# A change to a kernel

A Trainium2 kernel in raw Bass. Each change is traced through the code before it is run; then its result is given, and at the end why.

## The inputs

From the reference program:

~~~python
D_MODEL = 1024
BATCH = 1
SEQ = 512
DEPTH = 2
N_HEADS = D_MODEL // 128
HEAD_DIM = 64
ATTN_W = N_HEADS * 2 * HEAD_DIM
CONV_CH = D_MODEL
CONV_K = 31
D_FF = ((8 * D_MODEL // 3 + 255) // 256) * 256
NUM_BUCKETS = 32
MAX_DISTANCE = 128
Q_BLOCK = 128
N_BRANCH = 2
MIX_IN = 3 * ATTN_W + 2 * CONV_CH + N_BRANCH * D_MODEL
N_MOD = 9
EPS = 1e-6
kernel_name = "hybrid_diffattn_conformer_conv_macaron_adaln"
_drawn_inputs = setup_inputs
def setup_inputs(seed: int = 0) -> dict:
    key = jax.random.key(seed)
    ks = jax.random.split(key, 32)
    def nrm(k, shape, scale):
        return jax.random.normal(k, shape, jnp.float32) * scale
    def gain(k, shape):
        return 1.0 + 0.05 * jax.random.normal(k, shape, jnp.float32)
    L, D = DEPTH, D_MODEL
    return {
        "x": nrm(ks[0], (BATCH, SEQ, D), 1.0),
        "c": nrm(ks[1], (BATCH, D), 1.0),
        "ffn1_norm": gain(ks[2], (L, D)),
        "ffn1_w_in": nrm(ks[3], (L, D, 2 * D_FF), D ** -0.5),
        "ffn1_w_out": nrm(ks[4], (L, D_FF, D), D_FF ** -0.5),
        "mix_norm": gain(ks[5], (L, D)),
        "w_mix_in": nrm(ks[6], (L, D, MIX_IN), D ** -0.5),
        "lambda_q1": nrm(ks[7], (L, HEAD_DIM), 0.1),
        "lambda_k1": nrm(ks[8], (L, HEAD_DIM), 0.1),
        "lambda_q2": nrm(ks[9], (L, HEAD_DIM), 0.1),
        "lambda_k2": nrm(ks[10], (L, HEAD_DIM), 0.1),
        "subln_gain": gain(ks[11], (L, 2 * HEAD_DIM)),
        "w_attn_branch": nrm(ks[12], (L, ATTN_W, D), ATTN_W ** -0.5),
        "conv_dw": nrm(ks[13], (L, CONV_K, CONV_CH), CONV_K ** -0.5),
        "conv_dw_bias": nrm(ks[14], (L, CONV_CH), 0.02),
        "conv_ln_gain": gain(ks[15], (L, CONV_CH)),
        "conv_ln_bias": nrm(ks[16], (L, CONV_CH), 0.02),
        "w_conv_branch": nrm(ks[17], (L, CONV_CH, D), CONV_CH ** -0.5),
        "w_mix_out": nrm(ks[18], (L, D, D), D ** -0.5),
        "ffn2_norm": gain(ks[19], (L, D)),
        "ffn2_w_in": nrm(ks[20], (L, D, 2 * D_FF), D ** -0.5),
        "ffn2_w_out": nrm(ks[21], (L, D_FF, D), D_FF ** -0.5),
        "ada_w": nrm(ks[22], (L, D, N_MOD * D), 0.5 * D ** -0.5),
        "ada_b": nrm(ks[23], (L, N_MOD * D), 0.02),
        "rel_bias": nrm(ks[24], (N_HEADS, NUM_BUCKETS), 0.5),
        "final_norm": gain(ks[25], (D,)),
    }
def setup_inputs(seed=0):
    import zlib
    import numpy as np
    out = dict(_drawn_inputs(seed))
    spreads = {}
    factors = {'ffn1_norm': 5.051,
     'mix_norm': 4.316,
     'lambda_q1': 5.259,
     'lambda_k1': 59.56,
     'lambda_q2': 8.0,
     'lambda_k2': 8.0,
     'subln_gain': 6.356,
     'conv_dw_bias': 8.0,
     'conv_ln_gain': 6.245,
     'conv_ln_bias': 28.801,
     'ffn2_norm': 5.474}
    for name, (base, spread) in spreads.items():
        noise = np.random.default_rng([zlib.crc32(name.encode()), seed]).standard_normal(out[name].shape)
        drawn = base * np.exp(spread * noise) if base else spread * noise
        out[name] = __import__('jax').numpy.asarray(drawn.astype(out[name].dtype))
    for name, factor in factors.items():
        out[name] = (out[name] * factor).astype(out[name].dtype)
    return out
~~~

## The kernel

This version passes the check below. Parts that the changes do not touch are left out, as marked.

~~~python
import math
from contextlib import ExitStack
import numpy as np
import concourse.bass as bass
from concourse import mybir
from concourse.bass import ds
F32 = mybir.dt.float32
F32R = mybir.dt.float32r
ACT = mybir.ActivationFunctionType
ALU = mybir.AluOpType
P = 128
D = 1024
TOK = 512
DEPTH = 2
HEADS = D // 128
HD = 64
CK = 31
# ... lines 18 to 23 left out
KT = D // P
FT = FF // P
QB = TOK // P
# ... lines 27 to 34 left out
ROWS_MAX = 4
# ... lines 36 to 38 left out
PH_USES = dict(ffn1_in=FT, ffn1_out=KT // 2, mix=3 * HEADS, gb=KT // 2, ab=KT // 2, brb=KT // 2, mo=KT // 2, ffn2_in=FT, ffn2_out=KT // 2)
def starts(sizes):
    out, at = {}, 0
# ... lines 42 to 46 left out
USE0, USES = starts(PH_USES)
AUXN = 3 + HEADS + 2
AUX_NORM = (0, 1, AUXN - 1)
# ... lines 50 to 53 left out
UNITS = 3 * KT + HEADS + KT
UNIT_NORM = (0, KT, UNITS - KT)
UNIT_HEAD, UNIT_LN = 2 * KT, 2 * KT + HEADS
ZERO_FFN1, ZERO_CONV, ZERO_LN, ZERO_MO, ZERO_FFN2, ZEROS = 1, 2, 3, 4, 5, 5
LN_MEAN, LN_VAR = 2, 4
SPLIT_AFTER = (1, 3)
LN_UNITS = {4: (0, 1), 5: (2, 3), 6: (4, 5, 6), 7: (7,)}
PC_NORM = (0, 8, 16)
# ... lines 62 to 67 stand in the diff
    n = np.maximum(dist, 0)
    exact = BUCKETS // 2
    nf = np.maximum(n, 1).astype(np.float32)
# ... lines 71 to 79 left out
def build(nc, a, onehot, out):
    ctx = ExitStack()
    names = {}
    def sem(name):
        if name not in names:
            names[name] = ctx.enter_context(nc.semaphore(name))
        return names[name]
    place = [(nc.sbuf_base + 31) // 32 * 32]
    def at(name, shape, dt, offset=None):
        size = int(np.prod(shape[1:])) * 4
        if offset is None:
            offset = place[0]
            place[0] += (size + 31) // 32 * 32
        assert offset + size <= nc.sbuf_usable_end - 64, name
        return nc.alloc_sbuf_tensor_at(name, shape, dt, offset=offset)
    KB = 1024
    X = at("x_res", [P, KT, TOK], F32)
    h0 = place[0]
    HHI = at("h_hi", [P, KT, TOK], F32R)
    HLO = at("h_lo", [P, KT, TOK], F32R)
    r0 = place[0]
    place[0] += 96 * KB
    raw = [at(f"w_raw{s}", [P, 8, P], F32) for s in range(2)]
    whi = [at(f"w_hi{s}", [P, 8, P], F32R) for s in range(2)]
    wlo = [at(f"w_lo{s}", [P, 8, P], F32R) for s in range(2)]
    SQ = at("squares", [P, TOK], F32)
    SSUM = at("running_sum", [P, TOK], F32)
    RSTD = at("rstd", [P, TOK], F32)
    T = [at(f"scaled{i}", [P, TOK], F32) for i in range(2)]
    F = [at(f"full{i}", [P, TOK], F32) for i in range(2)]
    raw_at = place[0]
    ada_raw = [at(f"ada_raw{i}", [P, D], F32, None if i < 2 else r0 + 2 * FT * TOK * 4 + (i - 2) * 4 * KB)
               for i in range(4)]
    acc0 = place[0]
    ACC = at("ada_acc", [P, D], F32)
    mr0 = place[0]
    MR = at("mod_rows", [P, TOK], F32)
    ACCH = at("ada_acc_hi", [P, D], F32R, raw_at)
    ACCL = at("ada_acc_lo", [P, D], F32R, raw_at + 4 * KB)
    SELR = at("row_select_r", [P, 64 + ROWS_MAX - 1], F32R)
    SEL = at("row_select", [P, 64 + ROWS_MAX - 1], F32)
    BT = at("bias_tile", [P, TOK], F32)
    ident = at("ident", [P, P], F32)
    invd = at("inv_d", [P, P], F32)
    PT = at("params", [P, DEPTH * PC], F32)
    PT2 = at("params2", [P, 2 * KT], F32)
    CA = at("c_act", [P, KT], F32)
# ... lines 127 to 132 stand in the diff
    spare = at("spare", [P, 1], F32)
    eps = at("eps", [P, 1], F32)
    root_warm = at("root_warm", [P, 1], F32)
# ... lines 136 to 145 left out
    AOHI = at("ao_hi", [P, KT, TOK], F32R, r0)
    AOLO = at("ao_lo", [P, KT, TOK], F32R, r0 + 16 * KB)
# ... lines 148 to 153 left out
    QT = at("q_t", [P, TOK], F32, ph)
    KTT = at("k_t", [P, TOK], F32, ph + 2 * KB)
    VT = at("v_t", [P, TOK], F32, ph + 4 * KB)
    OT = at("o_t", [P, TOK], F32, mr0)
    V = at("v", [P, QB, P], F32, ph + 6 * KB)
    WT = at("weights_t", [P, QB, TOK], F32, ph + 8 * KB)
    GB = at("gate_b", [P, KT, TOK], F32, ph)
    CLO = at("conv_lo", [P, KT, TOK], F32R, ph + 16 * KB)
    PR = [[at(f"probs{par}_{m}", [P, (3 + par) * P], F32, ph + 16 * KB + par * 3 * KB + m * (3 + par) * 512)
# ... lines 163 to 165 left out
    CAB = [at(f"conv_part{i}", [P, TOK], F32, z0 + 2176 + 2 * KB * i) for i in range(2)]
    ADA0 = at("ada_first", [P, KT, 2 * D], F32, r0)
    XS = at("x_rows", [P, QB, D], F32, r0 + 64 * KB)
    s0 = r0 + 80 * KB
    PV = [at(f"param_rows{l}", [P, P], F32, s0 + 512 * l) for l in range(DEPTH)]
    PV2 = at("param_rows2", [P, P], F32, s0 + 1024)
    OH = at("onehot_sb", [P, TOK + P], F32, s0 + 1536)
    TBR = at("table_rows", [P, BUCKETS], F32, s0 + 4096)
# ... lines 174 to 180 stand in the diff
    bank = [ctx.enter_context(nc.psum_tensor(f"bank{i}", [P, TOK], F32)) for i in range(8)]
    G = bank[0:2]
    S = bank[2:4]
    TP = bank[4:6]
    O = bank[6]
    AUX = bank[7]
    ROW_BANKS = ((O, AUX), (TP[1], TP[0]))
# ... lines 188 to 193 left out
    AOHI2, AOLO2, CW2 = flat(AOHI), flat(AOLO), flat(CW)
# ... lines 195 to 202 left out
    w_ada = a["ada_w"].rearrange("l (k p) f -> p (l k) f", p=P)
# ... lines 204 to 207 left out
    w_used = [sem(f"w_used{s}") for s in range(2)]
    acc_read = [sem(f"acc_read{b}") for b in range(2)]
    @block.sync
    def _(sp):
        def slab(pair, slot, src, n=8):
# ... lines 213 to 226 left out
        for l in range(DEPTH):
            pair = l * PAIRS
# ... lines 229 to 248 left out
        for half in range(2):
            for t in range(QB):
                sp.wait_ge(sem("y_ready"), (half + 1) * KT // 2)
                c0 = half * (D // 2)
                sp.dma_start(out[0, t * P:(t + 1) * P, c0:c0 + D // 2], YO[:, t, c0:c0 + D // 2]).then_inc(sem("y_out"), 16)
        sp.wait_ge(sem("y_out"), 16 * 2 * QB)
# ... lines 255 to 257 left out
    def _(pool):
        pool.memset(ident[:, :], 0.0).then_inc(sem("ident0"), 1)
        pool.memset(invd[:, :], 1.0 / D).then_inc(sem("consts"), 1)
        pool.memset(eps[:, :], EPS).then_inc(sem("consts"), 1)
        pool.memset(SEL[:, :], 0.0).then_inc(sem("sel0"), 1)
        pool.wait_ge(sem("sel0"), 1)
        pool.memset(SEL[:, ROWS_MAX - 1:ROWS_MAX], 1.0).then_inc(sem("consts"), 1)
# ... lines 265 to 272 stand in the diff
                    pool.wait_ge(sem("mod_summed"), seq + 1)
                else:
# ... lines 275 to 281 stand in the diff
            with pool.Fori(0, CHUNKS_IN[0]) as g:
                ada_chunk(l, g + 2, l * NMOD + g)
            with pool.Fori(0, CHUNKS_OUT) as g:
                ada_chunk(l, g + (2 + CHUNKS_IN[0]), l * NMOD + CHUNK_SEQ["ffn1_out"] + g)
            if l + 1 < DEPTH:
                with pool.Fori(0, CHUNKS_IN[1]) as g:
                    pool.wait_ge(acc_read[1], l * USES + USE0["mo"])
# ... lines 289 to 292 left out
    def _(act):
        def w_hi_part(pair, slot, n=8):
            act.wait_ge(w_raw[slot], (pair + 1) * 16)
            act.wait_ge(w_used[slot], pair)
            act.activation(whi[slot][:, 0:n, :], raw[slot][:, 0:n, :], ACT.Copy).then_inc(w_hi[slot], 1)
        def root(aux, unit, scale=1.0):
# ... lines 299 to 302 left out
        def unit_split(u, b, first, hi, func, scale, bias):
            act.wait_ge(sem("unit_t"), u + 1)
            act.wait_ge(sem("unit_lo"), u if first else u - 1)
            act.activation(F[b][:, :], T[b][:, :], func, bias=bias, scale=scale).then_inc(sem("unit_f"), 1)
            act.activation(hi, T[b][:, :], func, bias=bias, scale=scale).then_inc(sem("unit_hi"), 1)
# ... lines 308 to 310 left out
        def norm_units(l, k, pair):
            root(l * AUXN + AUX_NORM[k], l * UNITS + UNIT_NORM[k])
            for j in range(KT):
# ... lines 314 to 317 left out
                if j in SPLIT_AFTER:
                    w_hi_part(pair + 1, SPLIT_AFTER.index(j))
        def plain_hi(n, j):
            act.wait_ge(sem("ac_ready"), n + 1)
            act.activation(tile(HHI2, j), tile(X2, j), ACT.Copy, scale=AC[:, n % 3, ds(j, 1)]).then_inc(sem("plain_hi"), 1)
        def square_x(bank_use, t, n8, j):
            act.wait_ge(acc_read[t], bank_use + 1)
            act.wait_ge(sem("ssum_add"), n8 + j)
# ... lines 326 to 352 stand in the diff
            if h == len(BR):
                act.wait_ge(sem("br_again"), 16)
            act.activation(BR[h % len(BR)][:, 0:TOK], ROW_BANKS[h % 2][0][:, :], ACT.Copy).then_inc(sem("br_part"), 1)
            act.activation(BR[h % len(BR)][:, TOK:TOK + P], ROW_BANKS[h % 2][1][:, 0:P], ACT.Copy).then_inc(sem("br_copied"), 1)
            act.wait_ge(sem("br_copied"), h + 1)
            act.wait_ge(sem("br_part"), h + 1)
# ... lines 359 to 372 stand in the diff
            act.dma_start(BT[:, :], src).then_inc(sem("bt_in"), 16)
        load_bias_tile(0)
        for l in range(DEPTH):
            for w in range(2):
                n_in, n_out = f"ffn{w + 1}_in", f"ffn{w + 1}_out"
                norm_units(l, 2 * w, l * PAIRS + PAIR0[n_in])
                act.wait_ge(sem("first_gate"), l * 2 + w + 1)
                act.activation(T[0][:, :], F[1][:, :], ACT.Tanh, scale=0.5).then_inc(sem("g_tanh"), 1)
                act.wait_ge(sem("first_s"), l * 2 + w + 1)
                act.activation(SHI[:, 0, :], F[0][:, :], ACT.Copy).then_inc(sem("s_hi"), 1)
                with act.Fori(1, FT) as i:
                    p = l * PAIRS + PAIR0[n_in] + i
                    u = l * USES + USE0[n_in] + i
                    w_hi_part(p + 1, 0)
                    act.wait_ge(acc_read[0], u)
                    act.activation(T[0][:, :], G[0][:, :], ACT.Tanh, scale=0.5).then_inc(sem("g_tanh"), 1)
                    w_hi_part(p + 1, 1)
                    act.wait_ge(acc_read[1], u + 1)
                    act.activation(tile(SHI2, i), F[0][:, :], ACT.Copy).then_inc(sem("s_hi"), 1)
# ... lines 392 to 398 stand in the diff
                            plain_hi(l * 3 + 1 + 2 * w, i * 2 + m // 3)
                if w == 1:
                    continue
                norm_units(l, 1, l * PAIRS + PAIR0["mix"])
                def weights(i, hh):
                    act.wait_ge(sem("t_ready"), hh * 4 + (QB - i))
                    act.activation(WT[:, 0:i + 1, i * P:(i + 1) * P],
                                   TP[i % 2][:, 0:(i + 1) * P].rearrange("p (j t) -> p j t", t=P),
                                   ACT.Copy).then_inc(sem("wt_ready"), 1)
                def head_output(hh):
                    act.wait_ge(sem("o_ready"), hh + 1)
                    act.activation(OT[:, :], O[:, :], ACT.Copy).then_inc(sem("o_copied"), 1)
                    act.activation(SQ[:, :], O[:, :], ACT.Square).then_inc(sem("o_read"), 1)
                def mix(h, first):
# ... lines 413 to 415 left out
                    def exps(i):
                        par, si, n = i % 2, hh * 4 + (QB - 1 - i), (i + 1) * P
                        for m in range(2):
                            act.wait_ge(sem("max_done"), si * 2 + (m + 1))
                            act.activation(PR[par][m][:, 0:n], PR[par][m][:, 0:n], ACT.Exp, bias=nmx[:, par, m:m + 1],
                                           scale=-1.0, accum_out=rsum[:, par, m:m + 1]).then_inc(sem("exp_done"), 1)
                    def first_map(i):
                        par, si, n = i % 2, hh * 4 + (QB - 1 - i), (i + 1) * P
                        act.wait_ge(sem("inv_ready"), si + 1)
                        act.activation(PR[par][0][:, 0:n], PR[par][0][:, 0:n], ACT.Copy,
                                       scale=rinv[:, par, 0:1]).then_inc(sem("first_scaled"), 1)
# ... lines 427 to 467 left out
                for j in range(KT):
# ... lines 469 to 479 left out
                    if j < KT // 2:
                        act.activation(GB[:, 2 * j + 1, :], G[1][:, :], ACT.Tanh, scale=0.5).then_inc(acc_read[1], 1)
                    if j == 0:
                        unit_hi(l * UNITS + UNIT_HEAD + HEADS - 1, 0, AOHI[:, HEADS - 1, :])
                    if j == LN_MEAN:
                        act.wait_ge(sem("aux_ready"), l * AUXN + AUX_MEAN + 1)
                        act.activation(F[1][:, :], AUX[:, :], ACT.Copy).then_inc(sem("aux_read"), 1)
                    if j in (LN_MEAN, LN_MEAN + 1):
                        for n in range(4 * (j - LN_MEAN), 4 * (j - LN_MEAN) + 4):
                            act.wait_ge(sem("xc_ready"), l * KT + n + 1)
                            act.wait_ge(sem("lnadd"), l * KT + n)
                            act.activation(SQ[:, :], C[:, n, :], ACT.Square).then_inc(sem("lnsq"), 1)
                    if j == LN_VAR:
                        root(l * AUXN + AUX_VAR, l * UNITS + UNIT_LN)
                    for n in LN_UNITS.get(j, ()):
                        unit_split(l * UNITS + UNIT_LN + n, n % 2, n == 0, CHI[:, n, :], ACT.Silu,
                                   PT[:, ds(l * PC + PC_LNG + n, 1)], PT[:, ds(l * PC + PC_LNB + n, 1)])
                with act.Fori(0, KT // 2) as i:
                    for t in range(2):
                        w_hi_part(l * PAIRS + PAIR0["brb"] + i + 1, t)
                        act.wait_ge(sem("merged"), l * KT + i * 2 + (t + 1))
# ... lines 501 to 507 stand in the diff
        for j in range(KT):
            act.wait_ge(sem("yt_ready"), j + 1)
            act.activation(YO[:, :, j * P:(j + 1) * P], TP[j % 2][:, :].rearrange("p (t c) -> p t c", c=P), ACT.Copy)\
# ... lines 511 to 513 left out
    def _(dve):
        def w_lo_part(pair, slot, n=8):
            dve.wait_ge(w_hi[slot], pair + 1)
            dve.tensor_tensor(wlo[slot][:, 0:n, :], raw[slot][:, 0:n, :], whi[slot][:, 0:n, :].bitcast(F32),
                              ALU.subtract).then_inc(w_lo[slot], 1)
        def clear_sum():
            dve.memset(SSUM[:, :], 0.0).then_inc(sem("ssum_clear"), 1)
# ... lines 521 to 533 left out
        def unit_lo(u, b, lo, hi, shift=None):
# ... lines 535 to 561 left out
        def shift_columns(l, k):
            n = l * 3 + k
            sh = MODC[:, l * (NMOD * KT) + 3 * k * KT:l * (NMOD * KT) + (3 * k + 1) * KT]
            dve.tensor_copy(SHP[:, k, :, 0], sh).then_inc(sem("shift_parts"), 1)
            dve.wait_ge(sem("shift_parts"), 2 * n + 1)
            dve.tensor_tensor(SHP[:, k, :, 1], sh, SHP[:, k, :, 0].bitcast(F32), ALU.subtract).then_inc(sem("shift_parts"), 1)
        def plain_lo(n, j):
            dve.wait_ge(sem("plain_hi"), n * KT + j + 1)
            dve.scalar_tensor_tensor(out=tile(HLO2, j), in0=tile(X2, j), scalar=AC[:, n % 3, ds(j, 1)],
                                     in1=tile(HHI2, j).bitcast(F32), op0=ALU.mult, op1=ALU.subtract).then_inc(sem("plain_lo"), 1)
# ... lines 572 to 575 left out
        def add_square(n8, j):
            dve.wait_ge(sem("sq_ready"), n8 + j + 1)
            dve.wait_ge(sem("ssum_add"), n8 + j)
            dve.tensor_tensor(SSUM[:, :], SSUM[:, :], SQ[:, :], ALU.add).then_inc(sem("ssum_add"), 1)
# ... lines 580 to 595 left out
        def mod_rows(turn):
            dve.wait_ge(sem("mod_summed"), turn + 1)
            dve.wait_ge(sem("mod_turned"), turn)
            dve.tensor_copy(MR[0:64, :], O[0:64, :]).then_inc(sem("mod_copied"), 1)
        def mod_columns(layer, hc, rows, turn):
            dve.wait_ge(sem("mod_turned"), turn + 1)
            dve.tensor_tensor(MODC[:, ds(layer * (NMOD * KT) + hc * 4, rows * 4)], O[:, 0:rows * 4],
                              PT[:, ds(layer * PC + PC_ADA + hc * 4, rows * 4)], ALU.add).then_inc(sem("modc_ready"), 1)
        def scale_columns(l, k):
            return dve.scalar_tensor_tensor(out=AC[:, k, :], in0=MODC[:, ds(l * (NMOD * KT) + (3 * k + 1) * KT, KT)],
                                            scalar=1.0, in1=PT[:, ds(l * PC + PC_NORM[k], KT)], op0=ALU.add, op1=ALU.mult)
        def gate_columns(l, k):
            return dve.tensor_scalar(GC[:, k, :], MODC[:, ds(l * (NMOD * KT) + (3 * k + 2) * KT, KT)],
                                     0.5 if k == 1 else 0.25, None, ALU.mult)
        dve.memset(TB[BUCKETS:BUCKETS + 1, :], FAR).then_inc(sem("tb_rows"), 1)
        clear_sum()
        sum_cleared(1)
        dve.wait_ge(sem("ptp_ready"), 1)
# ... lines 614 to 654 stand in the diff
            dve.scalar_tensor_tensor(out=nlam[:, l:l + 1], in0=lam_exp[:, 2 * l + 1:2 * l + 2], scalar=lam_init,
                                     in1=lam_exp[:, 2 * l:2 * l + 1], op0=ALU.subtract, op1=ALU.subtract)\
                .then_inc(sem("lam_ready"), 1)
            dve.tensor_scalar(subg[:, l:l + 1], PT[:, l * PC + PC_SUB:l * PC + PC_SUB + 1], 1.0 - lam_init, None,
                              ALU.mult).then_inc(sem("lam_ready"), 1)
        dve.wait_ge(sem("lam_ready"), 2 * DEPTH)
        for l in range(DEPTH):
            for w in range(2):
                n_in, n_out = f"ffn{w + 1}_in", f"ffn{w + 1}_out"
# ... lines 664 to 666 left out
                dve.tensor_scalar(F[1][:, :], F[1][:, :], wshift[:, 0:1], None, ALU.add).then_inc(sem("first_gate"), 1)
                dve.wait_ge(sem("first_gate"), f + 1)
                dve.wait_ge(sem("g_tanh"), f * FT + 1)
                dve.scalar_tensor_tensor(out=T[1][:, :], in0=T[0][:, :], scalar=1.0, in1=F[1][:, :],
                                         op0=ALU.add, op1=ALU.mult).then_inc(sem("first_t"), 1)
                dve.wait_ge(sem("first_t"), f + 1)
                dve.scalar_tensor_tensor(out=F[0][:, :], in0=SQ[:, :], scalar=wshift[:, 1:2], in1=T[1][:, :],
                                         op0=ALU.add, op1=ALU.mult).then_inc(sem("first_s"), 1)
# ... lines 675 to 712 left out
                if w and chunks:
                    dve.wait_ge(sem("modc_ready"), (l + 1) * NMOD + 1)
                    scale_columns(l + 1, 0).then_inc(sem("ac_ready"), 1)
                    shift_columns(l + 1, 0)
                    dve.wait_ge(sem("ac_ready"), l * 3 + 4)
                if w == 0:
                    dve.wait_ge(sem("modc_ready"), l * NMOD + CHUNKS_IN[0] + 1)
                    scale_columns(l, 1)
                    gate_columns(l, 0).then_inc(sem("ac_ready"), 1)
                    shift_columns(l, 1)
                    dve.wait_ge(sem("ac_ready"), l * 3 + 2)
                clear_sum()
                with dve.Fori(0, KT // 2) as i:
                    for m in range(6):
                        p = l * PAIRS + PAIR0[n_out] + i * 3 + m // 2
                        if w == 0:
                            seq = l * NMOD + CHUNK_SEQ[n_out] + i
                            if m == 5:
                                mod_rows(seq + 1)
                            for k in OUT_STEPS[m][:1]:
                                ada_step(seq, k)
                        if m % 3 == 2:
# ... lines 735 to 741 stand in the diff
                        if w == 0:
                            for k in OUT_STEPS[m][1:]:
                                ada_step(seq, k)
                            if m == 3:
                                chunk_parts(seq)
                    if w == 0:
                        mod_columns(l, i * 2 + (4 + 2 * CHUNKS_IN[0]), 2, seq + 1)
# ... lines 749 to 751 left out
                dve.wait_ge(sem("modc_ready"), l * NMOD + CHUNKS_IN[0] + CHUNKS_OUT + 1)
# ... lines 753 to 755 left out
                g.then_inc(sem("ac_ready"), 1)
# ... lines 757 to 765 left out
                            dve.wait_ge(sem("cw_ready"), DEPTH)
# ... lines 767 to 906 left out
                with dve.Fori(0, KT // 2) as i:
                    for t in range(2):
                        j = i * 2 + t
                        w_lo_part(l * PAIRS + PAIR0["brb"] + i + 1, t)
                        if t == 0:
                            dve.wait_ge(acc_read[1], l * USES + USE0["brb"] + i)
                        dve.scalar_tensor_tensor(out=T[t][:, :], in0=tile(GB2, j), scalar=1.0, in1=G[t][:, :],
                                                 op0=ALU.add, op1=ALU.mult).then_inc(acc_read[t], 1)
                        dve.wait_ge(acc_read[t], l * USES + USE0["brb"] + i + 1)
                        dve.wait_ge(sem("m_lo"), l * KT + j)
                        dve.tensor_tensor(F[t][:, :], tile(GA2, j), T[t][:, :], ALU.add).then_inc(sem("merged"), 1)
# ... lines 918 to 920 left out
                clear_sum()
                with dve.Fori(0, KT // 2) as i:
                    for t in range(2):
# ... lines 924 to 930 stand in the diff
        for j in range(KT):
            dve.wait_ge(sem("unit_lo"), DEPTH * UNITS)
            if j >= 2:
                dve.wait_ge(sem("yt_ready"), j - 1)
            dve.scalar_tensor_tensor(out=T[j % 2][:, :], in0=X[:, j, :], scalar=PT2[:, j:j + 1], in1=RSTD[:, :],
                                     op0=ALU.mult, op1=ALU.mult).then_inc(sem("unit_t"), 1)
    @block.tensor
    def _(pe):
        def slab(pair, slot, acc, hi, lo, k0=0, n=8, first=True, last=True, ready=None, at=()):
            pe.wait_ge(w_hi[slot], pair + 1)
            pe.wait_ge(w_lo[slot], pair + 1)
            for k in range(n):
                if ready:
                    ready(k0 + k)
                if k in at:
                    at[k]()
                wh, wl = whi[slot][:, k, :], wlo[slot][:, k, :]
                pe.matmul(acc, wh, hi[:, k0 + k, :], start=first and k == 0, stop=False)
# ... lines 949 to 955 stand in the diff
                    at[k]()
                for slot, n in ((1, k - lag), (0, k)):
                    if not 0 <= n < KT:
                        continue
                    if n == 0:
                        pe.wait_ge(w_hi[slot], pair + 1)
                        pe.wait_ge(w_lo[slot], pair + 1)
                    if slot == 0:
                        ready(n)
# ... lines 965 to 985 stand in the diff
        def mean(aux, src):
# ... lines 987 to 996 stand in the diff
            mm.then_inc(sem("mod_summed"), 1)
        def mod_sum_parts(turn):
            pe.wait_ge(sem("acc_parts"), turn)
            pe.wait_ge(sem("modc_ready"), turn)
            for r in range(2):
                one = SELR[:, ROWS_MAX - 1 - r:ROWS_MAX - 1 - r + 64]
                pe.matmul(O[0:64, :], one, ACCH[:, r * TOK:(r + 1) * TOK], start=(r == 0), stop=False)
                mm = pe.matmul(O[0:64, :], one, ACCL[:, r * TOK:(r + 1) * TOK], start=False, stop=(r == 1))
            mm.then_inc(sem("mod_summed"), 1)
        def mod_turn(turn, rows):
            pe.wait_ge(sem("mod_copied"), turn + 1)
            for q in range(4):
                mm = pe.matmul(O[:, q:4 * rows:4], MR[0:64, q * P:(q + 1) * P], ident[0:64, 0:rows], start=True, stop=True)
            mm.then_inc(sem("mod_turned"), 1)
# ... lines 1011 to 1049 stand in the diff
                n_in, n_out = f"ffn{w + 1}_in", f"ffn{w + 1}_out"
                def ffn_tile(i):
                    p = l * PAIRS + PAIR0[n_in] + i
                    u = l * USES + USE0[n_in] + i
                    pe.wait_ge(acc_read[0], u)
                    slab(p, 0, G[0][:, :], HHI, HLO)
# ... lines 1056 to 1085 left out
                def turn_weights(i, hh):
# ... lines 1087 to 1092 left out
                    for j in range(i + 1):
                        mm = pe.transpose(TP[i % 2][:, j * P:(j + 1) * P], PR[i % 2][0][:, j * P:(j + 1) * P], ident[:, :])
                    mm.then_inc(sem("t_ready"), 1)
                def values(hh):
                    pe.wait_ge(sem("wt_ready"), hh * 4 + 4)
                    pe.wait_ge(sem("o_read"), hh)
                    for j in range(QB):
                        mm = pe.matmul(O[:, j * P:TOK], V[:, j, :], WT[:, j, j * P:TOK], start=(j == 0), stop=(j == QB - 1))
# ... lines 1101 to 1104 left out
                def mix(h, first):
# ... lines 1106 to 1108 left out
                    def scores(i):
                        si, n = hh * 4 + (QB - 1 - i), (i + 1) * P
                        pe.wait_ge(sem("max_done"), si * 2)
                        for m in range(2):
                            mm = pe.matmul(S[m][:, 0:n], QT[m * HD:(m + 1) * HD, i * P:(i + 1) * P],
                                           KTT[m * HD:(m + 1) * HD, 0:n], start=True, stop=True)
                        mm.then_inc(sem("s_ready"), 1)
                    def turn_v():
                        pe.wait_ge(acc_read[0], b + 2)
                        pe.wait_ge(sem("wt_ready"), hh * 4)
                        for j in range(QB):
                            mm = pe.transpose(TP[0][:, j * P:(j + 1) * P], VT[:, j * P:(j + 1) * P], ident[:, :])
# ... lines 1121 to 1172 left out
                with pe.Fori(0, KT // 2) as i:
                    for t in range(2):
                        pe.wait_ge(acc_read[t], l * USES + USE0["brb"] + i)
                        slab(l * PAIRS + PAIR0["brb"] + i, t, G[t][:, :], CHI, CLO,
                             ready=lambda k: pe.wait_ge(sem("unit_lo"), l * UNITS + UNIT_LN + k + 1))
                with pe.Fori(0, KT // 2) as i:
                    for t in range(2):
# ... lines 1180 to 1186 stand in the diff
                pe.wait_ge(sem("y_ready"), j - 1)
            for t in range(QB):
                mm = pe.transpose(TP[j % 2][:, t * P:(t + 1) * P], T[j % 2][:, t * P:(t + 1) * P], ident[:, :])
            mm.then_inc(sem("yt_ready"), 1)
    ctx.close()
NAMES = ["x", "c", "ffn1_norm", "ffn1_w_in", "ffn1_w_out", "mix_norm", "w_mix_in", "lambda_q1", "lambda_k1",
         "lambda_q2", "lambda_k2", "subln_gain", "w_attn_branch", "conv_dw", "conv_dw_bias", "conv_ln_gain",
# ... lines 1194 to 1211 left out
~~~

## The check

Each version is built for the chip and then run in the instruction-level simulator with its race detector on. The run must end, and the outputs must be finite and agree with the reference within bounds. A version can fail by a data race, a semaphore race, a deadlock, NaN or inf, wrong values, a read of memory that it has not written, or a refusal by the build. The simulator fills memory that was never written with NaN and refuses most reads of bytes that still belong to an earlier tile.

## Change 1, to the kernel above

~~~diff
--- before.py
+++ after.py
@@ -62,6 +62,7 @@
 PC_DWB, PC_LNG, PC_LNB, PC_SUB, PC_ADA = 24, 32, 40, 48, 49
 PC = PC_ADA + NMOD * KT
 DVE_TAPS = CK
+BIAS_FIRST = 3
 def bias_selection():
     x = np.arange(TOK + P)
     dist = (TOK - 1) - x
@@ -127,6 +128,7 @@
     MODC = at("modulation", [P, DEPTH * NMOD * KT], F32)
     AC = at("norm_scale", [P, 3, KT], F32)
     GC = at("gates", [P, 3, KT], F32)
+    row_sq = at("row_squares", [P, QB], F32)
     SHP = at("shift_parts", [P, 3, KT, 2], F32R)
     wshift = at("w_shift", [P, 2], F32)
     CW = at("conv_taps", [P, DEPTH * HEADS, CK], F32)
@@ -174,7 +176,7 @@
     TB = at("table_t", [P, HEADS], F32, s0 + 4224)
     TBX = at("table_wide", [P, HEADS, P], F32, s0 + 4256)
     LV = at("lambda_rows", [P, DEPTH, 4, HD], F32, s0 + 8352)
-    ACC0 = at("ada_acc_first", [P, 2 * D], F32, h0 + 16 * KB)
+    ACC0 = at("ada_acc_first", [P, 2 * D], F32, raw_at)
     BR = [at(f"bias_row{i}", [P, TOK + P], F32, h0 + (8 if i < 3 else 24) * KB + 2560 * (i % 3)) for i in range(6)]
     CWR = at("tap_rows", [P, DEPTH, D], F32, h0)
     YO = at("y_rows", [P, QB, D], F32, r0)
@@ -265,8 +267,14 @@
         pool.wait_ge(sem("ident0"), 1)
         pool.affine_select(out=ident[:, :], in_=ident[:, :], compare_op=ALU.not_equal, fill=1.0, base=0,
                            pattern=[[-1, P]], channel_multiplier=1).then_inc(sem("consts"), 1)
-        for k in range(KT):
-            pool.dma_start(ADA0[:, k, :], w_ada[:, k, 0:2 * D]).then_inc(sem(f"ada0_in{k}"), 16)
+        for part in (1, 0):
+            for k in range(KT):
+                cut = slice(part * D, (part + 1) * D)
+                pool.dma_start(ADA0[:, k, cut], w_ada[:, k, cut]).then_inc(sem(f"ada0_in{k}"), 16)
+        for l in range(DEPTH):
+            for n, name in enumerate(("lambda_q1", "lambda_k1", "lambda_q2", "lambda_k2")):
+                pool.dma_start(LV[:, l, n, :], bass.AP(a[name].tensor, l * HD, [[0, P], [1, HD]]))\
+                    .then_inc(sem("lambda_in"), 16)
         def ada_chunk(layer, m, seq):
             for k in range(KT):
                 if k < 4:
@@ -275,7 +283,7 @@
                     pool.wait_ge(sem("ada_step"), seq * KT + (k - 3))
                 pool.dma_start(ada_raw[k % 4][:, :], w_ada[:, ds(layer * KT + k, 1), ds(m * D, D)].rearrange("p o f -> p (o f)"))\
                     .then_inc(sem(f"ada_in{k % 4}"), 16)
-        pool.wait_ge(sem("ada0_step"), KT)
+        pool.wait_ge(sem("ada0_step"), 2 * KT)
         pool.wait_ge(sem("lam_dots"), 2 * DEPTH)
         pool.wait_ge(sem("br_ready"), HEADS)
         for l in range(DEPTH):
@@ -326,27 +334,14 @@
             act.activation(SQ[:, :], tile(X2, j), ACT.Square).then_inc(sem("sq_ready"), 1)
         act.dma_start(PV2[KT:2 * KT, :], a["c"][0, :].rearrange("(r c) -> r c", c=P)).then_inc(sem("rows2_in"), 16)
         act.dma_start(PV2[0:KT, :], a["final_norm"].rearrange("(r c) -> r c", c=P)).then_inc(sem("rows2_in"), 16)
-        for l in range(DEPTH):
-            act.dma_start(CWR[0:CK, l, :], a["conv_dw"][l, :, :]).then_inc(sem("taps_in"), 16)
         act.dma_start(TBR[0:HEADS, :], a["rel_bias"]).then_inc(sem("table_in"), 16)
         act.dma_start(OH[0:BUCKETS + 1, :], onehot).then_inc(sem("table_in"), 16)
         for l in range(DEPTH):
-            for n, name in enumerate(("lambda_q1", "lambda_k1", "lambda_q2", "lambda_k2")):
-                act.dma_start(LV[:, l, n, :], bass.AP(a[name].tensor, l * HD, [[0, P], [1, HD]]))\
-                    .then_inc(sem("lambda_in"), 16)
+            act.dma_start(CWR[0:CK, l, :], a["conv_dw"][l, :, :]).then_inc(sem("taps_in"), 16)
         act.wait_ge(sem("pt_ready"), 1)
         act.activation(CA[:, :], PT2[:, KT:2 * KT], ACT.Silu).then_inc(sem("ca_ready"), 1)
         act.wait_ge(sem("consts"), 4)
-        for j in range(KT):
-            act.wait_ge(sem("xp_ready"), j + 1)
-            act.activation(X[:, j, :], bank[2 + j % 2][:, :], ACT.Copy).then_inc(sem("x_ready"), 1)
-            act.wait_ge(sem("ssum_add"), j)
-            act.activation(SQ[:, :], bank[2 + j % 2][:, :], ACT.Square).then_inc(sem("sq_ready"), 1)
-        act.wait_ge(sem("tapsp_ready"), DEPTH)
-        for l in range(DEPTH):
-            act.activation(CW2[:, l * HEADS * CK:(l + 1) * HEADS * CK], G[l][:, 0:HEADS * CK], ACT.Copy)\
-                .then_inc(sem("cw_ready"), 1)
-        for h in range(HEADS):
+        def bias_row(h):
             act.wait_ge(sem("br_ready"), h + 1)
             if h >= len(BR):
                 act.wait_ge(sem(f"br_out{h % len(BR)}"), 16)
@@ -359,14 +354,28 @@
             act.dma_start(BD[h, :].rearrange("(p x) -> p x", p=P), BR[h % len(BR)][:, :]).then_inc(sem(f"br_out{h % len(BR)}"), 16)
             if h == 0:
                 act.dma_start(BD[HEADS, :].rearrange("(p x) -> p x", p=P), BR[0][:, :]).then_inc(sem("br_again"), 16)
+        for h in range(BIAS_FIRST):
+            bias_row(h)
+        for j in range(KT):
+            act.wait_ge(sem("xp_ready"), j + 1)
+            act.activation(X[:, j, :], bank[2 + j % 2][:, :], ACT.Copy).then_inc(sem("x_ready"), 1)
+        for h in range(BIAS_FIRST, HEADS):
+            bias_row(h)
+        for s in range(2):
+            w_hi_part(0, s)
+        for t in range(QB):
+            act.activation(YO[:, t, :], XS[:, t, :], ACT.Square, accum_out=row_sq[:, t:t + 1]).then_inc(sem("rows_squared"), 1)
+        act.wait_ge(sem("tapsp_ready"), DEPTH)
+        for l in range(DEPTH):
+            act.activation(CW2[:, l * HEADS * CK:(l + 1) * HEADS * CK], G[l][:, 0:HEADS * CK], ACT.Copy)\
+                .then_inc(sem("cw_ready"), 1)
         for i in range(len(BR)):
             act.wait_ge(sem(f"br_out{i}"), 16 * len(range(i, HEADS, len(BR))))
+        act.wait_ge(sem("cw_ready"), DEPTH)
+        for j in range(KT):
+            plain_hi(0, j)
         act.wait_ge(sem("lam_dots"), 2 * DEPTH)
         act.activation(lam_exp[:, :], lam_dot[:, :], ACT.Exp).then_inc(sem("lam_exps"), 1)
-        for s in range(2):
-            w_hi_part(0, s)
-        for j in range(KT):
-            plain_hi(0, j)
         def load_bias_tile(h):
             src = BD[ds(h, 1), :]
             src = bass.AP(src.tensor, src.offset + (P - 1), [[TOK + P - 1, P], [1, TOK]])
@@ -392,7 +401,7 @@
                 with act.Fori(0, KT // 2) as i:
                     for m in range(6):
                         if m % 3 == 2:
-                            square_x(l * USES + USE0[n_out] + i, m // 3, (l * 3 + 1 + 2 * w) * KT, i * 2 + m // 3)
+                            square_x(l * USES + USE0[n_out] + i, m // 3, (l * 3 + 2 * w) * KT, i * 2 + m // 3)
                         w_hi_part(l * PAIRS + PAIR0[n_out] + i * 3 + m // 2 + 1, m % 2,
                                   OUTG[(m + 2) % 3] if m < 4 else 8)
                         if m % 3 == 2 and l * 3 + 1 + 2 * w < DEPTH * 3:
@@ -501,7 +510,7 @@
                         act.activation(tile(MHI2, i * 2 + t), F[t][:, :], ACT.Copy).then_inc(sem("m_hi"), 1)
                 with act.Fori(0, KT // 2) as i:
                     for t in range(2):
-                        square_x(l * USES + USE0["mo"] + i, t, (l * 3 + 2) * KT, i * 2 + t)
+                        square_x(l * USES + USE0["mo"] + i, t, (l * 3 + 1) * KT, i * 2 + t)
                         w_hi_part(l * PAIRS + PAIR0["mo"] + i + 1, t)
                         plain_hi(l * 3 + 2, i * 2 + t)
         root(DEPTH * AUXN, DEPTH * UNITS)
@@ -614,41 +623,56 @@
         dve.tensor_copy(PT2[:, :], O[:, 0:2 * KT]).then_inc(sem("pt_ready"), 1)
         dve.wait_ge(sem("consts"), 4)
         dve.tensor_copy(SELR[:, :], SEL[:, :]).then_inc(sem("selr"), 1)
-        acc = ACC0[:, :]
-        dve.wait_ge(sem("ca_ready"), 1)
-        for j in range(KT):
-            add_square(0, j)
         dve.wait_ge(sem("tbp_ready"), 1)
         dve.tensor_scalar(TB[0:BUCKETS, :], TP[0][0:BUCKETS, 0:HEADS], -1.0, None, ALU.mult).then_inc(sem("tb_rows"), 1)
         dve.wait_ge(sem("tb_rows"), 2)
         dve.tensor_copy(TBX[0:BUCKETS + 1, :, :], TB[0:BUCKETS + 1, :].unsqueeze(2).to_broadcast([BUCKETS + 1, HEADS, P]))\
             .then_inc(sem("tbx_ready"), 1)
+        def first_step(part, k):
+            acc, cut = ACC0[:, part * D:(part + 1) * D], slice(part * D, (part + 1) * D)
+            n = (1 - part) * KT + k
+            dve.wait_ge(sem(f"ada0_in{k}"), 16 * (2 - part))
+            if k == 0:
+                dve.tensor_scalar(acc, ADA0[:, 0, cut], CA[:, 0:1], None, ALU.mult).then_inc(sem("ada0_step"), 1)
+                return
+            dve.wait_ge(sem("ada0_step"), n)
+            dve.scalar_tensor_tensor(out=acc, in0=ADA0[:, k, cut], scalar=CA[:, k:k + 1], in1=acc,
+                                     op0=ALU.mult, op1=ALU.add).then_inc(sem("ada0_step"), 1)
+        dve.wait_ge(sem("ca_ready"), 1)
         for k in range(KT):
-            dve.wait_ge(sem(f"ada0_in{k}"), 16)
-            if k == 0:
-                dve.tensor_scalar(acc, ADA0[:, 0, :], CA[:, 0:1], None, ALU.mult).then_inc(sem("ada0_step"), 1)
-                continue
-            dve.wait_ge(sem("ada0_step"), k)
-            dve.scalar_tensor_tensor(out=acc, in0=ADA0[:, k, :], scalar=CA[:, k:k + 1], in1=acc,
-                                     op0=ALU.mult, op1=ALU.add).then_inc(sem("ada0_step"), 1)
+            first_step(1, k)
+            if k in (4, 5):
+                l = k - 4
+                dve.wait_ge(sem("ptp_ready"), l + 2)
+                dve.tensor_copy(PT[:, l * PC:(l + 1) * PC], G[l][:, 256:256 + PC]).then_inc(sem("pt_ready"), 1)
+        w_lo_part(0, 0)
+        dve.wait_ge(sem("scale0_summed"), 1)
+        dve.tensor_copy(MR[0:64, :], O[0:64, :]).then_inc(sem("scale0_copied"), 1)
+        w_lo_part(0, 1)
+        dve.wait_ge(sem("scale0_turned"), 1)
+        dve.tensor_tensor(MODC[:, KT:2 * KT], O[:, 0:KT], PT[:, PC_ADA + KT:PC_ADA + 2 * KT], ALU.add).then_inc(sem("scale0_ready"), 1)
+        dve.wait_ge(sem("scale0_ready"), 1)
+        scale_columns(0, 0).then_inc(sem("ac_ready"), 1)
+        dve.wait_ge(sem("ac_ready"), 1)
+        first_step(0, 0)
+        for j in range(KT):
+            plain_lo(0, j)
+            if 0 < j:
+                first_step(0, j)
+            if j == 3:
+                for t in range(QB):
+                    dve.wait_ge(sem("rows_squared"), t + 1)
+                    dve.tensor_scalar(SSUM[:, t * P:(t + 1) * P], ident[:, :], row_sq[:, t:t + 1], None, ALU.mult)\
+                        .then_inc(sem("row_sums"), 1)
+        mod_rows(0)
+        mod_columns(0, 0, 2, 0)
+        dve.wait_ge(sem("modc_ready"), 1)
+        shift_columns(0, 0)
         dve.wait_ge(sem("lambda_in"), 16 * 4 * DEPTH)
         for l in range(DEPTH):
             for n in range(2):
                 dve.tensor_tensor_reduce(LV[:, l, 2 * n, :], LV[:, l, 2 * n, :], LV[:, l, 2 * n + 1, :], 1.0, 0.0,
                                          ALU.mult, ALU.add, lam_dot[:, 2 * l + n:2 * l + n + 1]).then_inc(sem("lam_dots"), 1)
-        for l in range(DEPTH):
-            dve.wait_ge(sem("ptp_ready"), l + 2)
-            dve.tensor_copy(PT[:, l * PC:(l + 1) * PC], TP[l][:, 0:PC]).then_inc(sem("pt_ready"), 1)
-        mod_rows(0)
-        mod_columns(0, 0, 4, 0)
-        dve.wait_ge(sem("modc_ready"), 1)
-        scale_columns(0, 0).then_inc(sem("ac_ready"), 1)
-        shift_columns(0, 0)
-        dve.wait_ge(sem("ac_ready"), 1)
-        for s in range(2):
-            w_lo_part(0, s)
-        for j in range(KT):
-            plain_lo(0, j)
         dve.wait_ge(sem("lam_exps"), 1)
         for l in range(DEPTH):
             lam_init = 0.8 - 0.6 * math.exp(-0.3 * l)
@@ -735,7 +759,7 @@
                             t = m // 3
                             update_x(p, m % 2, l * USES + USE0[n_out] + i, t, 2 * w, i * 2 + t)
                             sum_cleared(l * ZEROS + 1 + (ZERO_FFN2 if w else ZERO_FFN1))
-                            add_square((l * 3 + 1 + 2 * w) * KT, i * 2 + t)
+                            add_square((l * 3 + 2 * w) * KT, i * 2 + t)
                         w_lo_part(p + 1, m % 2, OUTG[(m + 2) % 3] if m < 4 else 8)
                         if m % 3 == 2 and l * 3 + 1 + 2 * w < DEPTH * 3:
                             plain_lo(l * 3 + 1 + 2 * w, i * 2 + m // 3)
@@ -924,7 +948,7 @@
                         p = l * PAIRS + PAIR0["mo"] + i
                         update_x(p, t, l * USES + USE0["mo"] + i, t, 1, i * 2 + t)
                         sum_cleared(l * ZEROS + 1 + ZERO_MO)
-                        add_square((l * 3 + 2) * KT, i * 2 + t)
+                        add_square((l * 3 + 1) * KT, i * 2 + t)
                         w_lo_part(p + 1, t)
                         plain_lo(l * 3 + 2, i * 2 + t)
         reciprocal(DEPTH * AUXN, DEPTH * RSN)
@@ -949,7 +973,7 @@
                 pe.matmul(acc, wh, lo[:, k0 + k, :], start=False, stop=False)
                 mm = pe.matmul(acc, wl, hi[:, k0 + k, :], start=False, stop=last and k == n - 1)
             mm.then_inc(w_used[slot], 1)
-        def two_slabs(pair, ready, shift=None, at={}):
+        def two_slabs(pair, ready, shift=None, at={}, late=False):
             lag = 4
             for k in range(KT + lag):
                 if k in at:
@@ -965,21 +989,32 @@
                     wh, wl, acc = whi[slot][:, n, :], wlo[slot][:, n, :], G[slot][:, :]
                     pe.matmul(acc, wh, HHI[:, n, :], start=n == 0, stop=False)
                     pe.matmul(acc, wh, HLO[:, n, :], start=False, stop=False)
-                    if shift is not None:
+                    if shift is not None and not late:
                         pe.matmul(S[slot][:, 0:2], wh, SHP[:, shift, n, :], start=n == 0, stop=False)
                         pe.matmul(S[slot][:, 0:2], wl, SHP[:, shift, n, :], start=False, stop=n == KT - 1)
                     mm = pe.matmul(acc, wl, HHI[:, n, :], start=False, stop=n == KT - 1)
-                    if n == KT - 1:
+                    if n == KT - 1 and not late:
                         mm.then_inc(w_used[slot], 1)
                     elif shift is not None and slot == 1:
                         mm.then_inc(sem("plain_read"), 1)
+            if late:
+                mod_sum(0, ACC0, 2)
+                mod_turn(0, 2)
+                pe.wait_ge(sem("shift_parts"), 2)
+                for slot in range(2):
+                    for n in range(KT):
+                        wh, wl = whi[slot][:, n, :], wlo[slot][:, n, :]
+                        pe.matmul(S[slot][:, 0:2], wh, SHP[:, shift, n, :], start=n == 0, stop=False)
+                        mm = pe.matmul(S[slot][:, 0:2], wl, SHP[:, shift, n, :], start=False, stop=n == KT - 1)
+                    mm.then_inc(w_used[slot], 1)
         def entry(l, k, name):
             n = l * 3 + k
             for t in range(2):
                 pe.wait_ge(acc_read[t], l * USES + USE0[name])
-            pe.wait_ge(sem("shift_parts"), 2 * (n + 1))
+            if n:
+                pe.wait_ge(sem("shift_parts"), 2 * (n + 1))
             two_slabs(l * PAIRS + PAIR0[name], lambda j: pe.wait_ge(sem("plain_lo"), n * KT + j + 1), k,
-                      {3: lambda: norm_mean(l * AUXN + AUX_NORM[k], (n + 1) * KT if n else KT)})
+                      {3 if n else 8: lambda: norm_mean(l * AUXN + AUX_NORM[k], n * KT)}, late=n == 0)
             for t in range(2):
                 pe.wait_ge(acc_read[t], l * USES + USE0[name] + 1)
             two_slabs(l * PAIRS + PAIR0[name] + 1, lambda j: pe.wait_ge(sem("unit_lo"), l * UNITS + UNIT_NORM[k] + j + 1))
@@ -987,10 +1022,11 @@
             pe.wait_ge(sem("aux_read"), aux)
             pe.matmul(AUX[:, :], invd[:, :], src, start=True, stop=True).then_inc(sem("aux_ready"), 1)
         def norm_mean(aux, n8):
+            pe.wait_ge(sem("row_sums"), QB)
             pe.wait_ge(sem("ssum_add"), n8)
             mean(aux, SSUM[:, :])
         def mod_sum(turn, src, rows):
-            pe.wait_ge(sem("modc_ready"), turn)
+            pe.wait_ge(sem("ada0_step"), 2 * KT)
             for r in range(rows):
                 mm = pe.matmul(O[0:64, :], SEL[:, ROWS_MAX - 1 - r:ROWS_MAX - 1 - r + 64],
                                src[:, r * TOK:(r + 1) * TOK], start=(r == 0), stop=(r == rows - 1))
@@ -1011,39 +1047,49 @@
         pe.wait_ge(sem("consts"), 4)
         pe.wait_ge(sem("rows2_in"), 32)
         pe.transpose(O[:, 0:2 * KT], PV2[0:2 * KT, :], ident[0:2 * KT, 0:2 * KT]).then_inc(sem("ptp_ready"), 1)
-        for j in range(KT):
-            if j >= 2:
-                pe.wait_ge(sem("sq_ready"), j - 1)
-            for t in range(QB):
-                if j == 0:
-                    pe.wait_ge(sem(f"x_in{t}"), 16)
-                mm = pe.transpose(bank[2 + j % 2][:, t * P:(t + 1) * P], XS[:, t, j * P:(j + 1) * P], ident[:, :])
-            mm.then_inc(sem("xp_ready"), 1)
         pe.wait_ge(sem("table_in"), 32)
         pe.transpose(TP[0][0:BUCKETS, 0:HEADS], TBR[0:HEADS, :], ident[0:HEADS, 0:HEADS]).then_inc(sem("tbp_ready"), 1)
-        pe.wait_ge(sem("taps_in"), 16 * DEPTH)
-        for l in range(DEPTH):
-            for h in range(HEADS):
-                mm = pe.transpose(G[l][:, h * CK:(h + 1) * CK], CWR[0:CK, l, h * P:(h + 1) * P], ident[0:CK, 0:CK])
-            mm.then_inc(sem("tapsp_ready"), 1)
         pe.wait_ge(sem("tbx_ready"), 1)
-        for h in range(HEADS):
+        def bias_row(h):
             if h >= 2:
                 pe.wait_ge(sem("br_copied"), h - 1)
             wide, narrow = ROW_BANKS[h % 2]
             pe.matmul(wide[:, :], TBX[0:BUCKETS + 1, h, :], OH[0:BUCKETS + 1, 0:TOK], start=True, stop=True)
             pe.matmul(narrow[:, 0:P], TBX[0:BUCKETS + 1, h, :], OH[0:BUCKETS + 1, TOK:TOK + P], start=True, stop=True)\
                 .then_inc(sem("br_ready"), 1)
-        pe.wait_ge(sem("br_copied"), HEADS)
+        for h in range(BIAS_FIRST):
+            bias_row(h)
+        for j in range(KT):
+            if j >= 2:
+                pe.wait_ge(sem("x_ready"), j - 1)
+            for t in range(QB):
+                if j == 0:
+                    pe.wait_ge(sem(f"x_in{t}"), 16)
+                mm = pe.transpose(bank[2 + j % 2][:, t * P:(t + 1) * P], XS[:, t, j * P:(j + 1) * P], ident[:, :])
+            mm.then_inc(sem("xp_ready"), 1)
         pe.wait_ge(sem("rows_in"), 16 * 8 * DEPTH)
         for l in range(DEPTH):
-            pe.transpose(TP[l][:, 0:PC], PV[l][0:PC, :], ident[0:PC, 0:PC]).then_inc(sem("ptp_ready"), 1)
+            pe.transpose(G[l][:, 256:256 + PC], PV[l][0:PC, :], ident[0:PC, 0:PC]).then_inc(sem("ptp_ready"), 1)
+        for h in range(BIAS_FIRST, HEADS):
+            bias_row(h)
+        pe.wait_ge(sem("pt_ready"), 1 + DEPTH)
+        pe.wait_ge(sem("taps_in"), 16 * DEPTH)
+        for l in range(DEPTH):
+            for h in range(HEADS):
+                mm = pe.transpose(G[l][:, h * CK:(h + 1) * CK], CWR[0:CK, l, h * P:(h + 1) * P], ident[0:CK, 0:CK])
+            mm.then_inc(sem("tapsp_ready"), 1)
+        pe.wait_ge(sem("br_copied"), HEADS)
+        pe.wait_ge(sem("ada0_step"), KT)
+        for r in range(2):
+            mm = pe.matmul(O[0:64, :], SEL[:, ROWS_MAX - 1 - r:ROWS_MAX - 1 - r + 64],
+                           ACC0[:, D + r * TOK:D + (r + 1) * TOK], start=(r == 0), stop=(r == 1))
+        mm.then_inc(sem("scale0_summed"), 1)
+        pe.wait_ge(sem("scale0_copied"), 1)
+        for q in range(4):
+            mm = pe.matmul(O[:, q:KT:4], MR[0:64, q * P:(q + 1) * P], ident[0:64, 0:2], start=True, stop=True)
+        mm.then_inc(sem("scale0_turned"), 1)
         pe.wait_ge(sem("cw_ready"), DEPTH)
-        pe.wait_ge(sem("ada0_step"), KT)
-        mod_sum(0, ACC0, 4)
-        mod_turn(0, 4)
         pe.wait_ge(sem("selr"), 1)
-        pe.wait_ge(sem("sq_ready"), KT)
         for l in range(DEPTH):
             pe.wait_ge(sem("o_read"), l * HEADS)
             for w in range(2):
@@ -1180,7 +1226,7 @@
                         pe.wait_ge(acc_read[t], l * USES + USE0["mo"] + i)
                         slab(l * PAIRS + PAIR0["mo"] + i, t, G[t][:, :], MHI, MLO,
                              ready=lambda k: pe.wait_ge(sem("m_lo"), l * KT + k + 1))
-        norm_mean(DEPTH * AUXN, (DEPTH * 3 + 1) * KT)
+        norm_mean(DEPTH * AUXN, DEPTH * 3 * KT)
         for j in range(KT):
             pe.wait_ge(sem("unit_t"), DEPTH * UNITS + j + 1)
             if j >= 2:
~~~

### Trace

1. The hunks in order.
   - Constant `BIAS_FIRST = 3`.
   - New tile `row_sq` [P, 4], 16 bytes.
   - `ACC0` moves from `h0 + 16 * KB` to `raw_at`.
   - Pool: `ADA0` is loaded in two column halves, part 1 first, both counted on `ada0_in{k}`; the lambda loads move here from Act.
   - Pool gate: `ada0_step` goes from KT to 2*KT.
   - Act: the start-up is reordered. `X` is copied without `SQ`, bias rows are split 3 + 5, `w_hi_part` comes earlier, and squares of `XS` go into `YO` with `accum_out=row_sq`.
   - Act and DVE: `square_x` and `add_square` bases drop by KT.
   - DVE: `first_step`, `PT` copied from `G[l][:, 256:]`, scale columns first, `SSUM` built from `ident` times `row_sq`, shift columns late.
   - PE: `two_slabs(late=True)`, a later `norm_mean`, new `scale0` matmuls, and reordered transposes.

2. `ACC0` at `raw_at`: 2 * 1024 * 4 = 8192 bytes, exactly `ada_raw[0]` and `ada_raw[1]`. Does the first `ada_chunk` overwrite it early? For l = 0, g = 0, seq is 0, and k < 4 waits `pool.wait_ge(sem("mod_summed"), seq + 1)`. That value is reached only when `mod_sum(0, ACC0, 2)` has read part 0. Part 1 is read by the earlier `scale0_summed` matmuls on the same PE. Matmuls complete in program order by the Trainium skill's TensorE page, so this closes.

3. `ada0_step` count: part 1 gives 1 to 8. `first_step(0, 0)` makes 9, and `first_step(0, k)` waits n = 8 + k. The last makes 16 = 2*KT, the value that `mod_sum` and Pool wait for. The chain agrees.

4. `ada0_in{k}`: Pool issues part 1 for k = 0..7, then part 0 for k = 0..7, with no wait between. Part 1 waits 16 and part 0 waits 32. Can an early increment of the part 0 DMA help meet 16? The Trainium skill's DMA page says that two DMAs in flight on one semaphore can do this, since 16 engines finish independently. Nothing in the printed code prevents it for k = 0. Eight transfers of 512 KiB stand between the two, so actual mixing needs an engine far ahead of the others. Whether the checker treats one queue's increments as ordered is not shown. The hazard stays open as a possible semaphore race.

5. The square sink is `act.activation(YO[:, t, :], XS[:, t, :], ACT.Square, accum_out=row_sq[:, t:t + 1])`. `YO = at("y_rows", [P, QB, D], F32, r0)` occupies 4 * 4096 = 16 KiB from r0. `ADA0 = at("ada_first", [P, KT, 2 * D], F32, r0)` occupies 64 KiB from r0, with 8 KiB per k. `YO[:, 0, :]` is therefore `ADA0[:, 0, 0:D]`, `YO[:, 1, :]` is `ADA0[:, 0, D:2*D]`, and t = 2, 3 cover both halves of k = 1. Is `ADA0` dead by then?

6. Act's waits before the first `YO` write are `pt_ready` 1, `consts` 4, `br_ready` up to 8, the `br_out`, `br_again`, `br_part` and `br_copied` waits, `xp_ready` up to 8, and `w_raw` and `w_used` in `w_hi_part(0, s)`. None is `ada0_in` or `ada0_step`. PE raises `br_ready` 8 after the `x` transposes, the parameter transposes and `tbx_ready`. DVE raises `tbx_ready` before any `first_step`. So even `first_step(1, 0)` is not ordered before the `YO` write by a printed chain.

7. The part 0 readers come still later. DVE runs `first_step(0, 0)` after `ac_ready` 1, which needs `scale0_turned`, for which PE first waits `tapsp`-side inputs, `br_copied` 8 and `ada0_step` 8. Nothing there waits for `rows_squared`. DVE first waits for that semaphore at j == 3, after `first_step(0, 3)`. In the other direction, Act waits for `ac_ready` only in `plain_hi(0, j)`, after the squares. So `YO[:, 0, :]` against the DVE read of `ADA0[:, 0, 0:D]` is unordered both ways.

8. The Pool DMA writing `ADA0[:, 0, 0:D]` is unordered with Act's write to the same bytes too: Pool issues it without waiting for Act, and Act never waits for its semaphore. If the squares land last, `first_step(0, 0)` multiplies x squared instead of `ada_w`. If the DMA lands last, the values happen to survive. The omitted sync lines could delay `w_raw`, but they issue weight slabs, and DVE reads part 0 only after later steps, so a gate on those reads would have to be explicit. Finding: two unordered accesses.

9. PSUM: parameters go to `G[l][:, 256:256 + PC]`, PC = 49 + 72 = 121, columns 256..376. Taps use 8 * 31 = 248 columns, 0..247. PE waits `pt_ready` 1 + DEPTH before writing the taps to that bank, so DVE's copy does not meet PE. Act's `cw_ready` precedes the main matmuls on `G`. This closes.

10. Bank `O`: `scale0_summed` follows `br_copied` 8. DVE copies to `MR`, PE waits `scale0_copied`, then DVE reads after `scale0_turned`. The next PE write is `mod_sum`, which waits `ada0_step` 16; DVE's later steps follow `ac_ready`, so its read of `O` is complete by then. This closes.

11. Deadlock: PE in the late `two_slabs` needs `plain_lo` 8, then `row_sums` 4 at key 8, then `ada0_step` 16. DVE reaches all of these without needing `mod_summed`, then `mod_rows(0)` meets it. `shift_parts` 2 follows `mod_turn`. Act's `lam_dots` wait follows `plain_hi`, and DVE computes the dots after `shift_columns`. No cycle shows.

12. Row sums: `ident` times `row_sq` gives a diagonal per 128-column block, and the `invd` matmul sums it to the token mean of squares. `norm_mean(0)` waits `ssum_add` 0 and `row_sums` 4. Later `add_square` bases start at (0)*8 for ffn1, 8 for mo, 16 for ffn2, matching n*KT. This closes.

13. Ranking: the `YO`/`ADA0` overlap is unordered on every schedule, among Act's write, Pool's DMA and DVE's read. The shared `ada0_in{k}` semaphore is met early but depends on how the DMA queue is modelled. The forecast is a data race on the first 16 KiB at r0, with a semaphore race as the nearest alternative.

Verdict before the run: it fails with a data race (chance of passing: 4 in 100).

### Result

The version failed with a semaphore race.

~~~text
SemaphoreRace: DVE (I-2897) waits for semaphore $120 ada0_in0 >= 16, which can be met by Pool (I-776) (incremented it to 16) and also by Pool (I-784) (incremented it to 32): on hardware the wait may pass after either.
~~~

## Trying a fix

Step 4 found it: I-776 and I-784 are likely the part 1 and part 0 loads counted on `ada0_in0`, 16 and 32. Part 0 must be issued after part 1's full count; a Pool wait does that without new semaphores. Steps 5 to 8 also need mending.

~~~diff
--- before.py
+++ after.py
@@ -271,4 +271,6 @@
             for k in range(KT):
                 cut = slice(part * D, (part + 1) * D)
+                if part == 0:
+                    pool.wait_ge(sem(f"ada0_in{k}"), 16)
                 pool.dma_start(ADA0[:, k, cut], w_ada[:, k, cut]).then_inc(sem(f"ada0_in{k}"), 16)
         for l in range(DEPTH):
@@ -365,5 +367,5 @@
             w_hi_part(0, s)
         for t in range(QB):
-            act.activation(YO[:, t, :], XS[:, t, :], ACT.Square, accum_out=row_sq[:, t:t + 1]).then_inc(sem("rows_squared"), 1)
+            act.activation(XS[:, t, :], XS[:, t, :], ACT.Square, accum_out=row_sq[:, t:t + 1]).then_inc(sem("rows_squared"), 1)
         act.wait_ge(sem("tapsp_ready"), DEPTH)
         for l in range(DEPTH):
@@ -996,5 +998,5 @@
                     if n == KT - 1 and not late:
                         mm.then_inc(w_used[slot], 1)
-                    elif shift is not None and slot == 1:
+                    elif shift is not None and slot == 1 and n < KT - 1:
                         mm.then_inc(sem("plain_read"), 1)
             if late:
~~~

Every second increment now follows the counted 16. Squares land in `XS`, whose last printed readers Act has awaited through `xp_ready` 8, so `ADA0` stays intact. The late pass raised `plain_read` eight times where the old code raised it seven; the third edit restores seven, which the unprinted waits likely expect. No space or semaphore is added. The main risk is another hidden fault in the reordered start-up, but the printed chains close, so passing is likely. Chance of passing: 75 in 100.

The patched version passed the check.

The passing run confirms the first edit; the patched version was not run on a chip. It cures the race with more order than needed: "Part 0 must be issued after part 1's full count" is false, since a semaphore per half would do. Each k's two loads no longer overlap, and the lambda loads queue behind the waits. The `XS` and `plain_read` edits were not tested alone; the latter guesses at left-out waits.

## Why change 1 failed

For a wait for at least a count, an uncounted increment is safe if it is ordered after the wait or after the increments counted; here it was after neither. The Trainium skill's DMA page adds that SDMA engines finish independently, and records stale data from this pattern on trn2, so results on a chip could be wrong too. Before the change, one printed DMA per k fed one wait for 16.

The trace in hindsight. Step 4 found the pair but left it a "possible semaphore race", relying on how far an engine must run ahead; step 13 then ranked it below the `YO`/`ADA0` overlap. Timing distance orders nothing. The race is there for every `k`, and seven transfers stand between its two loads, not the eight claimed.

Steps 5 to 8 rest on the code: the `YO` squares overlap `ADA0`, and nothing printed orders them against its loads or against `first_step(0, 0)`. That race was not reported before the stop; the patched version squares `XS` in place.

No step visited `if n == KT - 1 and not late:`. With `late`, n = 7 on slot 1 falls to the `elif`, which gives that call its eighth `plain_read` increment. The patched version restores 7. Neither the overlap nor the count has a run that shows its effect.

To carry over. When one DMA is split into two that are both in flight, give each its own semaphore, or issue the second only after a wait for the first, or wait only for the sum of both; on a shared one with none of these, a count of 16 does not show that the first has landed. Also re-trace every `elif` after a condition such as `and not late` is added.
